# A change to a kernel

A Trainium2 kernel in raw Bass. Each change is traced through the code before it is run; then its result is given, and at the end why.

## The inputs

From the reference program:

~~~python
D_MODEL = 1024
BATCH = 1
SEQ = 256
DEPTH = 1
DEC_BATCH = 1
DEC_SEQ = 64
PAST_LEN = 512
CHUNK = 64
N_META = 16
Q_BLOCK = 128
M_HEADS = 4
M_DK = D_MODEL // M_HEADS
M_DV = D_MODEL // M_HEADS
M_QK = M_HEADS * M_DK
M_V = M_HEADS * M_DV
CONV_W = 4
A_HEADS = 8
NOPE_DIM = 128
ROPE_DIM = 64
V_HEAD = 128
Q_LORA = 3 * D_MODEL // 8
KV_LORA = D_MODEL // 4
ROPE_THETA = 10000.0
ATTN_SCALE = (NOPE_DIM + ROPE_DIM) ** -0.5
N_EXPERTS = 32
TOP_K = 4
D_FF = D_MODEL
SWIGLU_LIMIT = 7.0
SWIGLU_ALPHA = 1.702
MOE_BLOCK = 128
EPS = 1e-6
IN_SIZES = (2 * M_QK, M_V, M_V, M_HEADS, M_HEADS, Q_LORA, KV_LORA, ROPE_DIM, D_MODEL, D_MODEL)
IN_SPLITS = tuple(int(s) for s in np.cumsum(IN_SIZES)[:-1])
D_IN = int(sum(IN_SIZES))
kernel_name = 'hybrid_mlstm_mla_moe_stream_step'
~~~

The reference program's inputs, by name, type and shape:

~~~text
x_prompt: float32 [1, 256, 1024]
x_sample: float32 [1, 64, 1024]
cache_kv_latent: float32 [1, 1, 512, 256]
cache_k_rope: float32 [1, 1, 512, 64]
state_mlstm_C: float32 [1, 1, 4, 256, 256]
state_mlstm_n: float32 [1, 1, 4, 256]
state_mlstm_m: float32 [1, 1, 4]
state_conv: float32 [1, 1, 3, 2048]
meta_tokens: float32 [16, 1024]
g_mix_norm: float32 [1, 1024]
w_in: float32 [1, 1024, 6856]
b_if: float32 [1, 8]
w_conv: float32 [1, 4, 2048]
b_conv: float32 [1, 2048]
g_mh_norm: float32 [1, 1024]
w_proj_a: float32 [1, 1024, 1024]
g_q_norm: float32 [1, 384]
g_kv_norm: float32 [1, 256]
w_uq: float32 [1, 384, 1536]
w_uk: float32 [1, 256, 8, 128]
w_uv: float32 [1, 256, 8, 128]
w_proj_b: float32 [1, 1024, 1024]
w_out: float32 [1, 1024, 1024]
g_ffn_norm: float32 [1, 1024]
w_router: float32 [1, 1024, 32]
b_router: float32 [1, 32]
w_gate_up: float32 [1, 32, 1024, 2048]
b_gate_up: float32 [1, 32, 2048]
w_down: float32 [1, 32, 1024, 1024]
b_down: float32 [1, 32, 1024]
g_final_norm: float32 [1024]
~~~

## The kernel

This version passes the check below. Parts that the changes do not touch are left out, as marked.

~~~python
import concourse.bass as bass
import numpy as np
from concourse import mybir
from contextlib import ExitStack
F32 = mybir.dt.float32
I32 = mybir.dt.int32
U32 = mybir.dt.uint32
ALU = mybir.AluOpType
ACT = mybir.ActivationFunctionType
AX = mybir.AxisListType
D = 1024
KD = D // 128
TS, TM, TX = 64, 16, 256
TP = TM + TX
NT = TS + TP
PAST = 512
ROWS = [(0, 128), (128, 128), (256, NT - 256)]
CHUNKS = [(0, 64), (64, 16)] + [(80 + 64 * c, 64) for c in range(4)]
KEYS = [(64, 128), (192, 128), (320, 16), (0, 64)]
MH, AH = 4, 8
NOPE, ROPE, KVL, QL = 128, 64, 256, 384
NE, TOPK, BLK = 32, 4, 64
MAXB = NE + NT * TOPK // BLK
NB1 = MAXB + 2
# ... lines 25 to 30 left out
for _name, _n in [("ident", 128), ("ones", 128), ("below", 128), ("cos", NT), ("sin", NT), ("swap", 128),
                  ("mask", NT), ("expert", NE), ("block", NB1), ("lane", 1),
                  ("slot", BLK), ("thr", 6), ("pad", 3), ("tok4", 12)]:
# ... lines 34 to 38 left out
VEC_AT = {name: sum(n for _, n in VEC[:j]) for j, (name, _) in enumerate(VEC)}
VEC_N = sum(n for _, n in VEC)
def constants():
# ... lines 42 to 48 left out
    half = ROPE // 2
    pos = np.concatenate([TM + PAST + np.arange(TS), np.arange(TP)]).astype(np.float32)
    freq = np.float32(10000.0) ** (-np.arange(half, dtype=np.float32) / np.float32(half))
# ... lines 52 to 54 left out
    put("swap", np.kron(np.eye(2), np.roll(np.eye(ROPE), half, axis=0)))
# ... lines 56 to 59 left out
    put("expert", np.tile(np.arange(NE), (128, 1)))
    put("block", np.tile(np.arange(NB1), (128, 1)))
    p = np.arange(128)[:, None]
    put("lane", p % 32)
    put("slot", np.tile(np.arange(BLK), (128, 1)))
    put("thr", np.tile(np.array([-1] + [BLK * n for n in range(1, 6)]), (128, 1)))
    first = np.repeat([c0 for c0, _ in ROWS], TOPK)[None, :]
    put("tok4", TOPK * (first + p - NT))
    put("pad", np.concatenate([TOPK * NT + p % BLK, 2 * (TOPK * NT + p % BLK) + p // BLK,
                               np.where(p % BLK, 2 * NT, NT - 1)], axis=1))
    return c
PANELS = [("low", 0), ("kv", 1), ("uq0", 2), ("ukuv", 3), ("qk0", 0), ("qk1", 1), ("qk2", 0), ("uq1", 2), ("qk3", 1),
# ... lines 72 to 78 stand in the diff
            (pair[:, 2 * (TS + TM):2 * NT].rearrange("p (c h t) -> p c h t", c=4, h=2)[:, :, h, :],
             src[:, TS + TM:NT].rearrange("p (c t) -> p c t", c=4))]
FILL_AT = {"q": 0, "ql": 1, 0: 2, 5: 3, 6: 4, 7: 5}
FILL_MLA = [("qk", n) for n in range(1, 16)] + [("v", n) for n in range(8)]
def mla_fill(hp, at):
    if hp == 3:
        at = {6: None, 7: 6}.get(at, at)
    n = 6 * hp + FILL_AT[at] if at in FILL_AT else len(FILL_MLA)
# ... lines 87 to 97 left out
def job_list():
# ... lines 99 to 139 left out
    j += [("out", 0, 0), ("out", 0, 1), ("out", 1, 0), ("x1T", 0, 0), ("x1T", 0, 1), ("out", 1, 1), ("lg", 0)]
    j += [("out", 2, 0), ("x1T", 1, 0), ("x1T", 1, 1), ("out", 2, 1), ("x1T", 2, 0), ("lg", 1), ("x1T", 2, 1)]
    j += [("pos",), ("cntT",), ("lg", 2), ("pend",), ("tab",), ("be",)]
    return j
JOBS = job_list()
JOB = {name: n for n, name in enumerate(JOBS)}
assert len(JOB) == len(JOBS)
def qcol(col):
    return col if col < TS else col + 3
def build(nc, i, o, x_rows_dram, y_rows_dram):
    with ExitStack() as ctx:
        def sb(name, shape, dt=F32):
# ... lines 152 to 170 stand in the diff
        mst = sb("mst", [4, 16])
        wprev = sb("wprev", [128, 4, 6])
        colT = sb("colT", [128, 6, 3, 4])
# ... lines 174 to 199 stand in the diff
        kvrow = r3(r_kv[:, 2016:3296], 4)
        rq = r_kv[:, 3296:3632]
        rk = r_kv[:, 3632:3968]
        sq = r3(r_v[:, 0:5 * NT], 5)
        kr_raw = r_v[0:64, 5 * NT:6 * NT]
        kr_tmp = r_v[0:64, 6 * NT:7 * NT]
        eps_x = r_v[:, 6 * NT:7 * NT]
        r_x = r_v[:, 7 * NT:8 * NT]
        rows4 = r3(r_o[0:4, :], 8)
        R_IG, R_LF, R_B, R_A, R_DN, R_WK = (rows4[:, n, :] for n in range(6))
        R_MX, R_WI = wrow[:, 0, :], wrow[:, 1, :]
        krow = r3(scratch[:, 0:1024], 2)
        vrow = r3(scratch[:, 2048:3076], 2)
        def wib(h):
            return u_pad[:, h, 0:NT] if h < 2 else wib_hi[:, h - 2, :]
        sT = r3(scratch[:, 6792:6920], 2)
        junk = scratch[:, 7048:7304]
        wexp = r3(scratch[:, 7304:7432], 2)
        C = r3(r_c[:, 0:2056], 8)
        num = r_c[:, 2056:3084].rearrange("p (b h e) -> p b h e", b=2, h=2)
        qn = r3(scratch[:, 0:672], 2)
        qlat = r3(scratch[:, 672:2016], 2)
        qr = scratch[0:64, 2016:2688]
        qx = scratch[:, 2688:3024]
        olat = scratch[:, 3360:4704].rearrange("p (r h t) -> p r h t", r=2, h=2)
        prob = [scratch[:, 4704:5280], scratch[:, 5280:5856], r_c[:, 2816:3392]]
        pT = [r3(x, 5) for x in (scratch[:, 5856:6496], scratch[:, 6496:7136], r_c[:, 3392:4032])]
        qtmp = scratch[:, 7648:7984]
        cache_row = r3(r_c[:, 0:1024], 4)
        cache_lat = r3(r_c[:, 1280:2304], 2)
        cache_kr = r_c[0:64, 2304:2816]
        ovT = r3(r_o[:, :], KD)
        mixed = r3(r_kv[:, 0:KD * NT], KD)
# ... lines 233 to 241 stand in the diff
            tab_at[0] += n
            assert tab_at[0] <= 16 * (NT + 3)
            return r_qk[0:rows, a:a + n]
# ... lines 245 to 248 left out
        onehot = small(12 * NE).rearrange("p (t k e) -> p t k e", t=3, k=4)
        chosen = r3(small(3 * NE), 3)
        gate = r3(small(24), 3)
# ... lines 252 to 255 left out
        cmpT = small(NB1, NE)
        idxf = r3(small(2 * NB1), 2)
        idx = r3(small(2 * NB1), 2)
        now = small(2)
        val4 = small(12)
# ... lines 261 to 263 left out
        gmat = r3(small(3 * NE), 3)
# ... lines 265 to 267 left out
        start = small(NE)
        be = small(NB1)
        bei = small(NB1)
# ... lines 271 to 300 stand in the diff
        b_i, b_f, m_first = (vec[0:4, VEC_AT[n]:VEC_AT[n] + 1] for n in ("b_i", "b_f", "state_mlstm_m"))
        banks = [ctx.enter_context(nc.psum_tensor(f"bank{b}", [128, 512], F32)) for b in range(8)]
        bank_full = [sem(f"bank_full{b}") for b in range(8)]
        bank_free = [sem(f"bank_free{b}") for b in range(8)]
        def bank(name):
            return banks[JOB[name] % 8]
        def filled(eng, *name):
            n = JOB[name]
            eng.wait_ge(bank_full[n % 8], n // 8 + 1)
        def taken(eng, *name):
            n = JOB[name]
            eng.wait_ge(bank_free[n % 8], n // 8 + 1)
        ld_const, ld_vec, ld_mem, ld_late, ld_ident, ld_bgu = map(sem, (
            "ld_const", "ld_vec", "ld_mem", "ld_late", "ld_ident", "ld_bgu"))
# ... lines 315 to 320 stand in the diff
        dn_in = [sem(f"dn_in{n}") for n in range(4)]
        (cq_ready, kv_ready, kr_ready, low_v, low_s, conv_done, sig_ready, qk_ready,
         tail_done, pad_set, ones_set, n_set, lg_d, lg_a, gates_x, gates4, wprev_ready, e_ready, q_scaled, hs_v, hs_s,
         hn_ready, q_ready, pmax, pnorm, mix_a, x1_ss, x1_v, x1_s, x2_ready, chosen_set, gate_x, gate_e, moe_tab,
         stored, stored_c) = map(sem, (
# ... lines 326 to 328 left out
             "x1_ss", "x1_v", "x1_s", "x2_ready", "chosen_set", "gate_x", "gate_e", "moe_tab", "stored", "stored_c"))
        m_glu, gates_set, kr_in = sem("m_glu"), sem("gates_set"), sem("kr_in")
        root_set, num_clear = sem("root_set"), sem("num_clear")
        gates_out, mx_in, emat_set, wi_in = sem("gates_out"), sem("mx_in"), sem("emat_set"), sem("wi_in")
        w_rt_set, gT_full, gT_taken = map(sem, ("w_rt_set", "gT_full", "gT_taken"))
        (m_xrow, m_gath, m_xg, m_gt, m_sig, m_hid, m_yrow, m_gate, m_up, m_down, m_store, m_dve, m_pick, m_turn, m_hidT,
         fin_v, fin_ss, fin_s, fin_out, all_out) = map(sem, (
             "m_xrow", "m_gath", "m_xg", "m_gt", "m_sig", "m_hid", "m_yrow", "m_gate", "m_up", "m_down", "m_store",
             "m_dve", "m_pick", "m_turn", "m_hidT", "fin_v", "fin_ss", "fin_s", "fin_out", "all_out"))
        m_rows_in, m_read = sem("m_rows_in"), sem("m_read")
        x_sent, yrow_free = sem("x_sent"), sem("yrow_free")
        nblkT_set, cmpT_set, gates_norm, tab_d, idx_set, table_clear, be_set, idx_now = map(sem, (
            "nblkT_set", "cmpT_set", "gates_norm", "tab_d", "idx_set", "table_clear", "be_set",
            "idx_now"))
        bd_full, bd_free, pool_goes = sem("bd_full"), sem("bd_free"), sem("pool_goes")
        fin_y = [sem(f"fin_y{n}") for n in range(12)]
# ... lines 345 to 351 stand in the diff
        in_at = {"kv": (4488, 256)}
        for n in range(4):
            in_at[f"qk{n}"] = (512 * n, 512)
# ... lines 355 to 360 left out
        for name, p in PANELS:
            if name == "low":
                w_q = pslot(p, 2048).rearrange("p (n k c) -> p n k c", n=2, k=KD)
                loads[name] = []
            elif name in in_at:
                at, n = in_at[name]
                PV[name] = r3(pslot(p, 8 * n), 8)
                loads[name] = [(PV[name], w_in[:, :, at:at + n])]
# ... lines 369 to 382 left out
            slot_sum[p] += 16 * len(loads[name])
            need[name] = slot_sum[p]
        def panel_here(eng, name):
# ... lines 386 to 391 stand in the diff
            for n in range(4):
                ks = slice(2 * n, 2 * n + 2)
                sp.dma_start(first[:, ks, :], i["first"][:, ks, :]).then_inc(ld_first[n], 16)
            def panel(name):
                slot = dict(PANELS)[name]
                for dst, src in loads[name]:
                    sp.dma_start(dst, src).then_inc(slot_in[slot], 16)
# ... lines 399 to 407 left out
            sp.dma_start(b_router_b[:, :], i["b_router"].broadcast_to([128, NE])).then_inc(ld_mem, 16)
# ... lines 409 to 449 left out
            sp.dma_start(x1[64:80, 0, :], i["meta_tokens"]).then_inc(ld_x1, 16)
            sp.dma_start(x1[80:128, 0, :], i["x_prompt"][0, 0:48, :]).then_inc(ld_x1, 16)
            sp.dma_start(x1[:, 1, :], i["x_prompt"][0, 48:176, :]).then_inc(ld_x1, 16)
# ... lines 453 to 460 stand in the diff
            panel("wo0")
# ... lines 462 to 487 stand in the diff
            sp.wait_ge(m_up, 8 * nb)
            for r in range(4):
                if r < 3:
                    sp.wait_ge(m_store, 16 * done[r] + 16)
                else:
                    sp.wait_ge(m_store, 16 * nb)
                for t, (c0, m) in enumerate(ROWS):
# ... lines 495 to 506 left out
        @block.tensor
        def _(pe):
# ... lines 509 to 515 left out
            def group(out, pairs, **kw):
                for n, (l, r) in enumerate(pairs):
                    ins = pe.matmul(out, l, r, start=(n == 0), stop=(n == len(pairs) - 1), **kw)
                return ins
            def turn(out, src):
                return pe.transpose(out, src, ident[0:src.shape[0], 0:src.shape[0]])
            def warm(b, n):
                for _ in range(n):
                    pe.matmul(b[:, 0:128], ident, ident, start=True, stop=True, skip_group_check=True)
            def project(name, panel, at, m, src=xT, kk=KD):
                b = begin(*name)
                end(group(b[0:m, 0:NT], [(PV[panel][:, k, at:at + m], src[:, k, :]) for k in range(kk)]), *name)
            low = [begin("igfr"), begin("cq", 0)]
            pe.wait_ge(root_set, 1)
            for _ in range(9):
                pe.matmul(low[0][:, 0:128], set_ones, set_ones, start=True, stop=True, skip_group_check=True)
            for k in range(KD):
# ... lines 533 to 537 left out
                for n in range(2):
                    ins = pe.matmul(low[n][:, 0:NT], w_first[:, k, 128 * n:128 * n + 128], xg_mix[:, k, :],
                                    start=(k == 0), stop=(k == KD - 1), skip_group_check=True)
# ... lines 541 to 563 left out
            def fill(name):
                if name is None:
                    return
                kind, n = name
# ... lines 568 to 571 left out
            pe.wait_ge(xt_ready, KD)
# ... lines 573 to 581 left out
            def gates_columns():
                pe.wait_ge(gates4, 1)
                b = begin("cols")
                for c, (c0, m) in enumerate(CHUNKS):
                    for q, row in enumerate((R_A, R_DN, R_WK)):
                        at = 12 * c + 4 * q
                        ins = turn(b[0:m, at:at + 4], row[:, c0:c0 + m])
                end(ins, "cols")
            def values_out(hp):
                for c in range(6):
                    taken(pe, "ol", hp, c)
                for h in (0, 1):
                    b = begin("ov", hp, h)
                    at = 128 * (2 * hp + h)
                    end(group(b[:, 0:NT], [(PV["uv"][:, r, at:at + 128], olat[:, r, h, :]) for r in (0, 1)]),
                        "ov", hp, h)
            def keys_back(c):
                c0, m = CHUNKS[c]
                q0 = qcol(c0)
# ... lines 601 to 605 left out
            def values_back(c):
                c0, m = CHUNKS[c]
                q0 = qcol(c0)
# ... lines 609 to 614 left out
                for p in range(2):
                    for j in range(2):
                        for g in range(2):
                            h = p + 2 * g
                            ins = pe.matmul(b[at_heads(g, m), 64 * p:64 * p + m], qk[:, 8 + 2 * h + j, q0:q0 + m],
                                            qk[:, 2 * h + j, q0:q0 + m], start=(j == 0), stop=(j == 1),
                                            skip_group_check=True)
                end(ins, "s", c)
            panel_here(pe, "ukuv")
            for hp in range(4):
                w = f"uq{hp // 2}"
                panel_here(pe, w)
                for h in (0, 1):
                    at = 192 * (2 * (hp % 2) + h)
                    project(("qn", hp, h), w, at, 128, cq, 3)
                b = begin("qr", hp)
                for k in range(3):
                    for h in (0, 1):
                        at = 192 * (2 * (hp % 2) + h) + 128
# ... lines 634 to 658 left out
                def scores(hp, c):
# ... lines 660 to 662 left out
                    parts = [(cache_lat, 0, PAST, cache_kr), (lat, 0, TS, krT)] if c == 0 else \
# ... lines 664 to 714 left out
            def heads_turned(c):
# ... lines 716 to 718 left out
                for k in range(4):
                    src = num[:, c % 2, k // 2, 128 * (k % 2):128 * (k % 2) + 128]
# ... lines 721 to 727 left out
            for c, (c0, m) in enumerate(CHUNKS):
                q0 = qcol(c0)
# ... lines 730 to 821 left out
            def count(t):
                n = ROWS[t][1]
                pe.wait_ge(chosen_set, t + 1)
                pe.matmul(pos[:, NE * t:NE * t + NE], cst("below")[0:n, :], chosen[0:n, t, :], start=(t == 0), stop=True,
                          skip_group_check=True)
                ins = pe.matmul(pos[:, NE * (t + 1):4 * NE].rearrange("p (a e) -> p a e", e=NE), cst("ones")[0:n, :],
                                chosen[0:n, t:t + 1, :].broadcast_to([n, 3 - t, NE]), start=(t == 0), stop=(t == 2),
                                skip_group_check=True)
                if t == 2:
                    end(ins, "pos")
                ins = pe.matmul(cntT[0:NE, 0:1], chosen[0:n, t, :], cst("ones")[0:n, 0:1], start=(t == 0), stop=(t == 2))
# ... lines 833 to 840 left out
            end(group(b[0:NE, 0:1], [(cst("below")[0:NE, 0:NE], nblkT[:, :])]), "pend")
            keep_going(begin("tab"), 5)
            pe.wait_ge(tab_d, 1)
            pairs = [(inslot[0:m, 4 * t + k, :], spread[0:m, 4 * t + k, :]) for t, (_, m) in enumerate(ROWS)
                     for k in range(4)]
            b = begin("tab")
            for n, (l, r) in enumerate(pairs):
                for half_ in range(2):
                    ins = pe.matmul(b[BLK * half_:BLK * half_ + BLK, 0:NB1], l, r, start=(n == 0), stop=(n == len(pairs) - 1),
                                    skip_group_check=True)
# ... lines 851 to 853 left out
            end(group(b[:, 0:NB1], [(cst("ones")[0:NE, :], cmpT[:, :])]), "be")
            def down_bias(b, t, s):
                c0, m = ROWS[t]
                return pe.matmul(b[0:m, :], gateT[:, c0:c0 + m], bd_rows[:, 512 * s:512 * s + 512], start=True, stop=True)
            xt_bank, ht_bank, gate_bank, up_bank, out_bank = (banks[n] for n in range(5))
            def tokens_turned():
                for k in range(8):
                    ins = turn(xt_bank[:, BLK * k:BLK * k + BLK], xrow[:, 128 * k:128 * k + 128])
# ... lines 862 to 867 left out
            def half(bank, t):
                return bank[BLK * t:BLK * t + BLK, :]
            def bias(b):
                pe.wait_ge(m_pick, b + 1)
                for q in range(4):
# ... lines 873 to 892 stand in the diff
                    for s in range(2):
# ... lines 894 to 907 stand in the diff
                pe.wait_ge(gates_set, 1)
                for t, (c0, m) in enumerate(ROWS):
                    ins = turn(xt_bank[0:NE, c0:c0 + m], gmat[0:m, t, :])
# ... lines 911 to 913 left out
            nb = pe.value_load(nbi[0:1, 0:1].bitcast(I32), min_val=NE, max_val=MAXB)
# ... lines 915 to 918 left out
            for k in range(8):
# ... lines 920 to 923 left out
                    for n in range(4):
                        down_bias(banks[4 + n], n // 2, n % 2).then_inc(bd_full, 1)
                if k == 5:
# ... lines 927 to 938 stand in the diff
                pe.wait_ge(m_read, b + 1)
# ... lines 940 to 955 stand in the diff
            hidden_turned(last)
# ... lines 957 to 963 stand in the diff
            def step(ins):
                steps[0] += 1
                ins.then_inc(act_step, 1)
                act.wait_ge(act_step, steps[0])
# ... lines 968 to 971 left out
            def signal(ins, s, v):
                ins.then_inc(s, 1)
                act.wait_ge(s, v)
            def copy(out, src, scale=1.0):
                return act.activation(out, src, ACT.Copy, scale=scale)
# ... lines 977 to 1006 left out
            for n, r in enumerate((rk, rq)):
                signal(act.activation(r, r, ACT.Sqrt), low_s, n + 1)
            def sigmoid_qk(n):
# ... lines 1010 to 1012 left out
                signal(act.activation(sig[:, n % 2, :], qk[:, n, :], ACT.Sigmoid), sig_ready, n + 1)
            act.wait_ge(pad_set, 1)
            def fill(name):
                if name is None:
                    return
                kind, n = name
# ... lines 1019 to 1055 left out
            for hp in range(4):
# ... lines 1057 to 1069 left out
                for c in range(8):
                    if c < 6:
# ... lines 1072 to 1075 left out
                        parts = [(0, PAST), (PAST, TS)] if c == 0 else [(0, CHUNKS[c][0] + m - TS)]
# ... lines 1077 to 1194 left out
            nb = act.value_load(nbi[0:1, 0:1].bitcast(I32), min_val=NE, max_val=MAXB)
# ... lines 1196 to 1201 left out
            with act.Fori(0, nb) as b:
                act.wait_ge(m_gt, b + 1)
                act.activation(sg, gt, ACT.Sigmoid, scale=ALPHA).then_inc(m_sig, 1)
# ... lines 1205 to 1207 left out
                copy(hidT[:, :, :], banks[1][:, :].rearrange("p (j s) -> p j s", j=4)).then_inc(m_hidT, 1)
                act.wait_ge(m_down, 4 * b + 4)
                copy(yrow, banks[4][:, :]).then_inc(m_yrow, 1)
# ... lines 1211 to 1230 left out
        def _(dve):
            steps = [0]
            def step(ins):
                steps[0] += 1
                ins.then_inc(dve_step, 1)
                dve.wait_ge(dve_step, steps[0])
# ... lines 1237 to 1240 left out
            def signal(ins, s, v):
                ins.then_inc(s, 1)
                dve.wait_ge(s, v)
            def ts(out, a, s1, op0, s2=None, op1=ALU.bypass):
                return dve.tensor_scalar(out, a, s1, s2, op0, op1)
            def tt(out, a, b, op):
                return dve.tensor_tensor(out, a, b, op)
# ... lines 1248 to 1302 left out
            def gates_chunk(c):
# ... lines 1304 to 1306 left out
                new = 8 if c == 0 else c + 1
# ... lines 1308 to 1312 left out
            def cols_out():
                filled(dve, "cols")
                p = bank(("cols",))
                def cols(c, g):
                    m, at, heads = CHUNKS[c][1], 12 * c, slice(0, 4) if g == 0 else slice(2, 4)
# ... lines 1318 to 1336 left out
            def fill(name):
                if name is None:
                    return
                kind, n = name
# ... lines 1341 to 1358 left out
            for hp in range(4):
# ... lines 1360 to 1384 left out
                for c in range(9):
                    if c < 6:
                        u, m = 6 * hp + c, CHUNKS[c][1]
                        s = st[0:2 * m, u % 3, :]
                        parts = [PAST, TS] if c == 0 else [CHUNKS[c][0] + m - TS]
# ... lines 1390 to 1433 left out
            def weigh(c):
                c0, m = CHUNKS[c]
                q0 = qcol(c0)
# ... lines 1437 to 1505 left out
            step(dve.memset(gate[:, 2, :], 0.0))
            step(dve.memset(gsum[:, 0:3], 1.0))
            signal(dve.memset(onehot[:, 2, :, :], 0.0), table_clear, 1)
# ... lines 1509 to 1514 left out
            def x1_scale(t):
# ... lines 1516 to 1518 left out
                signal(ts(r, r, 1.0 / D, ALU.mult, EPS, ALU.add), x1_v, t + 1)
                dve.wait_ge(x1_s, t + 1)
                step(dve.reciprocal(r, r))
            def x2_rows(t):
                m = ROWS[t][1]
                signal(stt(x2[0:m, t, :], x1[0:m, t, :], ss[0:m, 8 + t:9 + t], g_ffn_b[0:m, :], ALU.mult, ALU.mult),
                       x2_ready, t + 1)
            def choose(t):
                m = ROWS[t][1]
                filled(dve, "lg", t)
                take(stt(logit[0:m, t, :], bank(("lg", t))[0:m, 0:NE], ss[0:m, 8 + t:9 + t], b_router_b[0:m, :],
                         ALU.mult, ALU.add), "lg", t)
# ... lines 1531 to 1533 left out
                step(tt(onehot[0:m, t, :, :], cst("expert")[0:m, :].unsqueeze(1).broadcast_to([m, 4, NE]),
                        topif[0:m, t, 0:4].unsqueeze(2).broadcast_to([m, 4, NE]), ALU.is_equal))
                signal(dve.tensor_reduce(chosen[0:m, t, :], onehot[0:m, t, :, :].rearrange("p k e -> p e k"),
                                         AX.X, ALU.add), chosen_set, t + 1)
# ... lines 1538 to 1544 stand in the diff
            x2_rows(0)
            out_rows(1)
            x1_scale(1)
            x2_rows(1)
# ... lines 1549 to 1557 left out
            thr = cst("thr")
            take(tt(cmp6[0:NE, 0, :], bank(("cntT",))[0:NE, 0:1].broadcast_to([NE, 6]), thr[0:NE, :], ALU.is_gt), "cntT")
            signal(dve.tensor_reduce(nblkT, cmp6[0:NE, 0, :], AX.X, ALU.add), nblkT_set, 1)
            step(tt(cmp6, pos[:, 3 * NE:4 * NE].unsqueeze(2).broadcast_to([128, NE, 6]),
                    thr.unsqueeze(1).broadcast_to([128, NE, 6]), ALU.is_gt))
            step(dve.tensor_reduce(nblk, cmp6, AX.X, ALU.add))
            step(dve.tensor_tensor_scan(pend, cst("ones")[:, 0:NE], nblk, 0.0, ALU.mult, ALU.add))
            step(tt(start, pend, nblk, ALU.subtract))
            take(stt(posm, start.unsqueeze(1).broadcast_to([128, 3, NE]), float(BLK),
                     pos[:, 0:3 * NE].rearrange("p (t e) -> p t e", t=3), ALU.mult, ALU.add), "pos")
            step(tt(prod, onehot, posm.unsqueeze(2).broadcast_to([128, 3, 4, NE]), ALU.mult))
            step(dve.tensor_reduce(dest, prod, AX.X, ALU.add))
            d12 = dest.rearrange("p t k -> p (t k)")
            step(ts(blkc, d12, 1.0 / BLK, ALU.mult, -0.4921875, ALU.add))
# ... lines 1572 to 1585 stand in the diff
            take(tt(pendT, bank(("pend",))[0:NE, 0:1], nblkT, ALU.add), "pend")
            signal(ts(cmpT, cst("block", NE), pendT, ALU.is_ge), cmpT_set, 1)
            step(ts(start[0:1, :], start[0:1, :], 1.0, ALU.subtract, 0.0, ALU.max))
            step(dve.tensor_copy(firsti[0:1, :].bitcast(I32), start[0:1, :]))
            step(dve.tensor_copy(nbi[0:1, 0:1].bitcast(I32), pend[0:1, NE - 1:NE]))
            filled(dve, "tab")
            tab = bank(("tab",))
            step(ts(idxf[0:BLK, 0, :], tab[0:BLK, 0:NB1], cst("pad", BLK)[:, 0:1], ALU.add, 0.25, ALU.mult))
            step(ts(idxf[0:BLK, 0, :], idxf[0:BLK, 0, :], -0.375, ALU.add, 12582912.0, ALU.add))
            step(ts(idxf[0:BLK, 0, :], idxf[0:BLK, 0, :], 12582912.0, ALU.subtract, cst("pad", BLK)[:, 2:3], ALU.min))
            signal(dve.tensor_copy(idx[0:BLK, 0, :].bitcast(U32), idxf[0:BLK, 0, :]), idx_set, 1)
            filled(dve, "be")
            take(ts(be, bank(("be",))[:, 0:NB1], float(NE - 1), ALU.min), "be")
            signal(dve.tensor_copy(bei[0:1, :].bitcast(I32), be[0:1, :]), moe_tab, 1)
            dve.wait_ge(stored, 16 * 6)
            lane = cst("lane").broadcast_to([128, BLK])
            signal(ts(pick, lane, be[:, 0:1], ALU.is_equal), m_pick, 1)
            take(ts(idxf[:, 1, :], tab[:, 0:NB1], 2.0, ALU.mult, cst("pad")[:, 1:2], ALU.add), "tab")
            signal(dve.tensor_copy(idx[:, 1, :].bitcast(U32), idxf[:, 1, :]), idx_set, 2)
            for t in range(3):
# ... lines 1606 to 1613 stand in the diff
                x = x1[0:m, t, 512 * s:512 * s + 512]
                dve.wait_ge(bd_full, n + 1)
                signal(tt(x, banks[4 + n % 4][0:m, :], x, ALU.add), bd_free, n + 1)
            step(tt(later, turn_of.unsqueeze(2).broadcast_to([128, 3, 4, 4]),
                    cst("block")[:, 0:4].unsqueeze(1).unsqueeze(3).broadcast_to([128, 3, 4, 4]), ALU.is_equal))
            step(tt(later, later, gate[:, :, 0:4].unsqueeze(2).broadcast_to([128, 3, 4, 4]), ALU.mult))
# ... lines 1620 to 1626 stand in the diff
                dve.wait_ge(m_up, 8 * b + 8)
                ts(up, banks[3][:, :], LIMIT, ALU.min, -LIMIT, ALU.max).then_inc(m_read, 1)
                dve.wait_ge(m_sig, b + 1)
                dve.wait_ge(m_gt, b + 1)
                tt(gt, gt, sg, ALU.mult).then_inc(m_dve, 1)
# ... lines 1632 to 1641 stand in the diff
                ins = stt(x1[0:m, t, :], y_turn(t, r), gate_by[0:m, t, r:r + 1], x1[0:m, t, :], ALU.mult, ALU.add)
                if r < 3:
                    step(ins)
                else:
                    signal(ins, fin_sum, t + 1)
            def fin_mean(t):
                m = ROWS[t][1]
                r = ss[0:m, 12 + t:13 + t]
                dve.wait_ge(fin_ss, t + 1)
                signal(ts(r, r, 1.0 / D, ALU.mult, EPS, ALU.add), fin_v, t + 1)
            def fin_scale(t):
                m = ROWS[t][1]
# ... lines 1654 to 1659 stand in the diff
                    add_turn(t, r)
            add_turn(0, 3)
            add_turn(1, 3)
            fin_mean(0)
# ... lines 1664 to 1669 left out
        @block.gpsimd
        def _(pool):
            pool.memset(u_pad[:, :, 67:70], 0.0).then_inc(pad_set, 1)
# ... lines 1673 to 1675 left out
            for k in range(KD):
                pool.tensor_tensor(xT[:, k, :], xg_mix[:, k, :], r_x, ALU.mult).then_inc(xt_ready, 1)
            def store(dst, src, s=stored):
                pool.dma_start(dst, src).then_inc(s, 16)
            for t, (c0, m) in enumerate(KEYS):
# ... lines 1681 to 1687 left out
            def gate_rows_out():
                pool.wait_ge(gates4, 1)
                pool.dma_start(y_rows_dram[0:8, 0:NT].rearrange("(q h) t -> h q t", q=2), wrow[:, :, :]).then_inc(gates_out, 16)
                pool.wait_ge(gates_out, 16)
                for g in range(2):
                    pool.dma_start(emat[64 * g:64 * g + 64, :, :],
                                   y_rows_dram[2 * g:2 * g + 2, 0:NT].unsqueeze(0).broadcast_to([64, 2, NT])).then_inc(mx_in, 16)
                pool.dma_start(wib_hi[:, :, :], y_rows_dram[6:8, 0:NT].unsqueeze(0).broadcast_to([128, 2, NT])).then_inc(wi_in, 16)
            for n in range(16):
# ... lines 1697 to 1699 left out
                pool.tensor_copy(tail[:, 0, :, n], u_pad[:, n % 2, 64:67])
                pool.tensor_copy(tail[:, 1, :, n], u_pad[:, n % 2, 339:342]).then_inc(tail_done, 1)
            pool.wait_ge(tail_done, 16)
            pool.wait_ge(qk_ready, 16)
            pool.dma_start(u_pad[:, :, 0:NT], y_rows_dram[4:6, 0:NT].unsqueeze(0).broadcast_to([128, 2, NT])
# ... lines 1705 to 1728 left out
            for t, (c0, m) in enumerate(ROWS):
                pool.wait_ge(x2_ready, t + 1)
# ... lines 1731 to 1739 left out
            nb = pool.value_load(nbi[0:1, 0:1].bitcast(I32), min_val=NE, max_val=MAXB)
            pool.sem_inc(yrow_free, 1)
# ... lines 1742 to 1744 left out
            with pool.Fori(0, nb) as b:
# ... lines 1746 to 1763 left out
                pool.sem_inc(yrow_free, 1)
            pool.wait_ge(m_store, 16 * nb)
            pool.wait_ge(m_xrow, 16 * nb + 32)
# ... lines 1767 to 1817 left out
~~~

## The check

Each version is built for the chip and then run in the instruction-level simulator with its race detector on. The run must end, and the outputs must be finite and agree with the reference within bounds. A version can fail by a data race, a semaphore race, a deadlock, NaN or inf, wrong values, a read of memory that it has not written, or a refusal by the build. The simulator fills memory that was never written with NaN and refuses most reads of bytes that still belong to an earlier tile.

## Change 1, to the kernel above

~~~diff
--- before.py
+++ after.py
@@ -72,7 +72,10 @@
           ("v0", 0), ("v1", 1), ("g2", 2), ("o0", 0), ("o1", 1), ("pb0", 0), ("g3", 1), ("pb1", 2), ("g0", 0), ("pa0", 1),
           ("g1", 2), ("pa1", 0), ("wo0", 1), ("wo1", 2)]
 SLOT = 4096
-UPSLOT, DNSLOT = [4, 5, 3, 0], [1, 2]
+PIECE, HOMES = 2048, 16
+USE = [("up", 0), ("down", 0), ("down", 1), ("down", 2), ("up", 1), ("down", 3)] + [("up", k) for k in range(2, 8)]
+def home(e, n):
+    return (12 * e + n) % HOMES
 def by_chunk(pair, h, src):
     return [(pair[:, TS * h:TS * h + TS], src[:, 0:TS]),
             (pair[:, 2 * TS + TM * h:2 * TS + TM * h + TM], src[:, TS:TS + TM]),
@@ -152,19 +155,23 @@
             return ctx.enter_context(nc.sbuf_tensor(name, shape, dt))
         def sem(name):
             return ctx.enter_context(nc.semaphore(name))
-        ring = sb("ring", [128, 6 * SLOT])
-        r_xt = sb("r_xt", [128, KD * NT])
-        r_o = sb("r_o", [128, KD * NT])
-        r_kv = sb("r_kv", [128, 3968])
+        def r3(ap, a):
+            return ap.rearrange("p (a b) -> p a b", a=a)
+        ring = sb("ring", [128, HOMES * PIECE])
+        spare = ring[:, 12 * PIECE:HOMES * PIECE]
+        r_xt, r_v, r_o = (spare[:, KD * NT * n:KD * NT * (n + 1)] for n in range(3))
+        stage = sb("stage", [128, 4, 1024])
+        r_kv = stage[:, :, :].rearrange("p a b -> p (a b)")[:, 0:3968]
         r_qk = sb("r_qk", [128, 16 * (NT + 3)])
-        r_v = sb("r_v", [128, KD * NT])
+        r_rt = sb("r_rt", [128, 256])
         r_c = sb("r_c", [128, 4112])
         const = sb("const", [128, CONST_N])
         bgu = sb("bgu", [128, 512])
         vec = sb("vec", [128, VEC_N])
         b_router_b = sb("b_router_b", [128, NE])
-        u_pad = sb("u_pad", [128, 2, NT + 6])
-        sig = sb("sig", [128, 2, NT + 3])
+        usig = sb("usig", [128, 4 * NT + 18])
+        u_pad = r3(usig[:, 0:2 * NT + 12], 2)
+        sig = r3(usig[:, 2 * NT + 12:4 * NT + 18], 2)
         tail = sb("tail", [128, 2, 3, 16])
         tailrow = sb("tailrow", [96, 128])
         ss = sb("ss", [128, 16])
@@ -174,26 +181,25 @@
         hs = sb("hs", [128, 8, 2])
         nrow = sb("nrow", [8, 2, 128])
         st = sb("st", [128, 3, 8])
-        wrow = sb("wrow", [4, 2, NT])
-        emat = sb("emat", [128, 2, NT])
-        wib_hi = sb("wib_hi", [128, 2, NT])
+        rowt = sb("rowt", [128, 2048])
+        emat = r3(rowt[:, 0:2 * NT], 2)
+        wib_hi = r3(rowt[:, 2 * NT:4 * NT], 2)
+        wrow = r3(rowt[0:4, 4 * NT:6 * NT], 2)
         def cst(name, rows=128):
             at, n = CONST_AT[name]
             return const[0:rows, at:at + n]
-        def r3(ap, a):
-            return ap.rearrange("p (a b) -> p a b", a=a)
         ident = cst("ident")
-        scratch = ring[:, 4 * SLOT:6 * SLOT]
+        scratch = ring[:, 0:2 * SLOT]
         first = r3(scratch[:, 0:KD * (NT + 256)], KD)
         x_raw, w_first = first[:, :, 0:NT], first[:, :, NT:NT + 256]
         xg_mix = r3(scratch[:, KD * (NT + 256):KD * (NT + 256) + KD * NT], KD)
         x_sq = r_qk[:, 0:KD * NT]
         set_ones = scratch[:, 2 * SLOT - 128:2 * SLOT]
-        bd_rows = r_v[0:NE, 0:1024]
+        bd_rows = rowt[0:NE, 1024:2048]
         xT = r3(r_xt[:, :], KD)
         qk = r3(r_qk[:, :], 16)
         vT = r3(r_v[:, :], KD)
-        oT = r3(ring[:, 3 * SLOT:3 * SLOT + KD * NT], KD)
+        oT = r3(ring[:, 2 * SLOT:2 * SLOT + KD * NT], KD)
         cq = r3(r_kv[:, 0:1008], 3)
         lat = r3(r_kv[:, 1008:1680], 2)
         krT = r_kv[0:64, 1680:2016]
@@ -233,9 +239,9 @@
         x1 = r3(r_c[:, 0:3072], 3)
         x2 = r3(r_qk[:, 0:3072], 3)
         x1T = r3(r_o[:, :], KD)
-        g_ffn_b = r_v[:, 1216:2240]
-        g_fin_b = r_xt[:, 0:1024]
-        w_rt = r3(r_xt[:, 1024:1280], KD)
+        g_ffn_b = rowt[:, 0:1024]
+        g_fin_b = rowt[:, 0:1024]
+        w_rt = r3(r_rt[:, :], KD)
         tab_at = [3072]
         def small(n, rows=128):
             a = tab_at[0]
@@ -271,30 +277,25 @@
         nbi = small(2)
         firsti = small(NE)
         pick = small(BLK)
-        inslot = r3(r_kv[:, 0:12 * BLK], 12)
-        inblk = r3(r_kv[:, 1536:1536 + 12 * NB1], 12)
-        spread = r3(r_o[:, 384:384 + 12 * NB1], 12)
-        prod = r_o[:, 0:384].rearrange("p (t k e) -> p t k e", t=3, k=4)
-        cmp6 = r_v[:, 2240:2240 + NE * 6].rearrange("p (e n) -> p e n", n=6)
-        xg = r3(r_kv[:, 0:512], 8)
-        hidT = r3(r_kv[:, 512:1024], 4)
-        gt = r_kv[:, 1024:1536]
-        up = r_kv[:, 2048:2560]
-        sg = r_o[:, 0:512]
-        gateT = r_o[0:NE, 2048:2048 + NT]
-        hid = r_v[:, 0:512]
-        xrow = r_v[0:BLK, 1216:2240]
-        yrow = r_xt[:, 1280:1792]
-        def up_w(k):
-            at = UPSLOT[k // 2] * SLOT + 2 * D * (k % 2)
-            return ring[:, at:at + 2 * D]
+        inslot = r3(usig[:, 0:12 * BLK], 12)
+        spread = r3(r_c[:, 3072:3072 + 12 * NB1], 12)
+        prod = usig[:, 768:1152].rearrange("p (t k e) -> p t k e", t=3, k=4)
+        prod_g = r_c[:, 3072:3456].rearrange("p (t k e) -> p t k e", t=3, k=4)
+        cmp6 = r_c[:, 3920:3920 + NE * 6].rearrange("p (e n) -> p e n", n=6)
+        xg = r3(r_qk[:, 0:512], 8)
+        hidT = r3(r_qk[:, 512:1024], 4)
+        gt = r_qk[:, 1024:1536]
+        up = r_qk[:, 1536:2048]
+        sg = r_qk[:, 2048:2560]
+        hid = r_qk[:, 2560:3072]
+        gateT = r_c[0:NE, 3584:3584 + NT]
+        xrow = usig[0:BLK, 0:1024]
+        yrow = r_c[:, 3072:3584]
+        def piece(e, n):
+            return ring[:, PIECE * home(e, n):PIECE * home(e, n) + PIECE]
         def y_turn(t, r):
-            n = 3 * r + t
-            at = 4 * SLOT + D * n if n < 8 else 3 * SLOT + D * (n - 8)
+            at = D * (3 * r + t)
             return ring[0:ROWS[t][1], at:at + D]
-        def dn_w(j):
-            at = DNSLOT[j // 2] * SLOT + 2 * D * (j % 2)
-            return ring[:, at:at + 2 * D].rearrange("p (s f) -> p s f", s=2)
         V_GMIX, V_BCONV, V_WCONV, V_GMH, V_GQ, V_GKV, V_N0, V_GFFN = (VEC_AT[n] for n in (
             "g_mix_norm", "b_conv", "w_conv", "g_mh_norm", "g_q_norm", "g_kv_norm", "state_mlstm_n", "g_ffn_norm"))
         convst = r3(vec[:, VEC_AT["state_conv"]:VEC_AT["state_conv"] + 48], 3)
@@ -315,6 +316,7 @@
         ld_first = [sem(f"ld_first{n}") for n in range(4)]
         ld_w_q, xg_even, xg_odd, sq_odd, sq_sum, x_var, x_root, xt_ready = map(sem, (
             "ld_w_q", "xg_even", "xg_odd", "sq_odd", "sq_sum", "x_var", "x_root", "xt_ready"))
+        ld_fin, staged = sem("ld_fin"), sem("staged")
         ld_cache, ld_x1, ld_C, stored_kv = sem("ld_cache"), sem("ld_x1"), sem("ld_C"), sem("stored_kv")
         slot_in = [sem(f"slot_in{n}") for n in range(4)]
         up_in = [sem(f"up_in{n}") for n in range(8)]
@@ -345,7 +347,8 @@
         fin_sum = sem("fin_sum")
         dve_step, act_step = sem("dve_step"), sem("act_step")
         def pslot(slot, n):
-            return ring[:, slot * SLOT:slot * SLOT + n]
+            at = SLOT * (3 + slot if slot < 3 else 2)
+            return ring[:, at:at + n]
         w_in = i["w_in"][0].rearrange("(k p) c -> p k c", p=128)
         sq_w = {n: i[w][0].rearrange("(k p) c -> p k c", p=128)
                 for n, w in (("pa", "w_proj_a"), ("pb", "w_proj_b"), ("wo", "w_out"))}
@@ -386,6 +389,12 @@
             eng.wait_ge(slot_in[dict(PANELS)[name]], need[name])
         gu = i["w_gate_up"][0].rearrange("e (k p) f -> p e k f", p=128)
         dn = i["w_down"][0].rearrange("e (j p s) f -> p e j (s f)", p=128, s=2)
+        def experts_of(eng, b):
+            e, e1 = (eng.value_load(bei[0:1, bass.ds(eng.snap(b + n), 1)].bitcast(I32), min_val=0, max_val=NE - 1)
+                     for n in (0, 1))
+            def four(expert, n):
+                return ring[:, bass.ds(eng.snap((3 * expert + n) % 4 * (4 * PIECE)), 4 * PIECE)]
+            return (None, None, four(e, 2)), (four(e1, 0), four(e1, 1)), e, e1
         block = ctx.enter_context(nc.Block())
         @block.sync
         def _(sp):
@@ -453,8 +462,12 @@
             sp.dma_start(x1[0:80, 2, :], i["x_prompt"][0, 176:256, :]).then_inc(ld_x1, 16)
             sp.dma_start(g_ffn_b, i["g_ffn_norm"].broadcast_to([128, D])).then_inc(ld_late, 16)
             sp.dma_start(bd_rows, i["b_down"][0]).then_inc(ld_late, 16)
+            def gate_up_in(e, k, src):
+                sp.dma_start(piece(e, k), src).then_inc(up_in[k], 16)
+            def down_in(e, j, src):
+                sp.dma_start(piece(e, 8 + j), src).then_inc(dn_in[j], 16)
             for k in range(4):
-                sp.dma_start(up_w(k), gu[:, 0, k, :]).then_inc(up_in[k], 16)
+                gate_up_in(0, k, gu[:, 0, k, :])
             filled(sp, "g", 3)
             panel("pa1")
             filled(sp, "ya", 3)
@@ -462,26 +475,43 @@
             filled(sp, "g", 7)
             panel("wo1")
             sp.dma_start(w_rt, i["w_router"][0].rearrange("(k p) e -> p k e", p=128)).then_inc(ld_late, 16)
-            sp.dma_start(g_fin_b, i["g_final_norm"].rearrange("(a d) -> a d", a=1).broadcast_to([128, D])
-                         ).then_inc(ld_late, 16)
             filled(sp, "ya", 7)
             for k in range(4, 8):
-                sp.dma_start(up_w(k), gu[:, 0, k, :]).then_inc(up_in[k], 16)
+                gate_up_in(0, k, gu[:, 0, k, :])
             filled(sp, "out", 2, 0)
             filled(sp, "out", 2, 1)
             for j in range(4):
-                sp.dma_start(dn_w(j).rearrange("p s f -> p (s f)"), dn[:, 0, j, :]).then_inc(dn_in[j], 16)
+                down_in(0, j, dn[:, 0, j, :])
+            for k in range(4):
+                if k == 2:
+                    filled(sp, "lg", 2)
+                sp.wait_ge(up_in[k], 16)
+                gate_up_in(1, k, gu[:, 1, k, :])
+            sp.wait_ge(x2_ready, 3)
+            sp.dma_start(g_fin_b, i["g_final_norm"].rearrange("(a d) -> a d", a=1).broadcast_to([128, D])
+                         ).then_inc(ld_fin, 16)
             sp.wait_ge(moe_tab, 1)
-            with sp.Fori(1, NE) as e:
-                before = sp.value_load(firsti[0:1, bass.ds(e, 1)].bitcast(I32), min_val=0, max_val=MAXB)
-                for k in range(8):
-                    sp.wait_ge(m_up, before * 8 + k + 1)
-                    sp.dma_start(up_w(k), gu[:, bass.ds(e, 1), k, :].rearrange("p a f -> p (a f)")
-                                 ).then_inc(up_in[k], 16)
+            def last_block(e):
+                return sp.value_load(firsti[0:1, bass.ds(e + 1, 1)].bitcast(I32), min_val=0, max_val=MAXB)
+            def expert_in(e, phase, first_k=0):
+                old, before = last_block(e - 2) if first_k == 0 else None, last_block(e - 1)
+                for k in range(first_k, 8):
+                    if k < 4:
+                        sp.wait_ge(m_down, old * 4 + k + 1)
+                    else:
+                        sp.wait_ge(m_up, before * 8 + k - 3)
+                    sp.wait_ge(up_in[k], 16 * e)
+                    gate_up_in(phase, k, gu[:, bass.ds(e, 1), k, :].rearrange("p a f -> p (a f)"))
                 for j in range(4):
-                    sp.wait_ge(m_down, before * 4 + j + 1)
-                    sp.dma_start(dn_w(j).rearrange("p s f -> p (s f)"),
-                                 dn[:, bass.ds(e, 1), j, :].rearrange("p a f -> p (a f)")).then_inc(dn_in[j], 16)
+                    sp.wait_ge(m_up, before * 8 + j + 5)
+                    sp.wait_ge(dn_in[j], 16 * e)
+                    down_in(phase, j, dn[:, bass.ds(e, 1), j, :].rearrange("p a f -> p (a f)"))
+            expert_in(1, 1, 4)
+            expert_in(2, 2)
+            expert_in(3, 3)
+            with sp.Fori(0, NE // 4 - 1) as n:
+                for phase in range(4):
+                    expert_in(sp.snap(4 * n + 4 + phase), phase)
             nb = sp.value_load(nbi[0:1, 0:1].bitcast(I32), min_val=NE, max_val=MAXB)
             done = [sp.value_load(firsti[0:1, NE - 3 + r:NE - 2 + r].bitcast(I32), min_val=0, max_val=MAXB)
                     for r in range(3)]
@@ -873,20 +903,25 @@
                     pe.matmul(half(gate_bank if q < 2 else up_bank, q % 2), pick[32 * q:32 * q + 32, :],
                               bgu[32 * q:32 * q + 32, :],
                               start=True, stop=False, skip_group_check=True)
-            def gate_up(k, e):
-                pe.wait_ge(up_in[k], 16 * e + 16)
-                w = up_w(k)
+            def gate_up(k, left, right):
+                parts = (left, right)
                 if k < 7:
                     for q in range(4):
                         ins = pe.matmul(half(gate_bank if q < 2 else up_bank, q % 2), xg[:, k, :],
-                                        w[:, 512 * q:512 * q + 512], start=False, stop=False, skip_group_check=True)
+                                        parts[q % 2](q // 2), start=False, stop=False, skip_group_check=True)
                     ins.then_inc(m_up, 1)
                     return
-                for bank_, q0, done in ((gate_bank, 0, m_gate), (up_bank, 2, m_up)):
+                for bank_, g, done in ((gate_bank, 0, m_gate), (up_bank, 1, m_up)):
                     for t in range(2):
-                        ins = pe.matmul(half(bank_, t), xg[:, 7, :], w[:, 512 * (q0 + t):512 * (q0 + t) + 512],
-                                        start=False, stop=True, skip_group_check=True)
+                        ins = pe.matmul(half(bank_, t), xg[:, 7, :], parts[t](g), start=False, stop=True,
+                                        skip_group_check=True)
                     ins.then_inc(done, 1)
+            def fixed(e, n):
+                p = piece(e, n)
+                return [lambda g, t=t: p[:, 1024 * g + 512 * t:1024 * g + 512 * t + 512] for t in range(2)]
+            def moving(fours, n, u):
+                w, s = fours[n // 4][:, PIECE * (n % 4):PIECE * (n % 4) + PIECE], stage[:, u % 4, :]
+                return [lambda g: w[:, 1024 * g:1024 * g + 512], lambda g: s[:, 512 * g:512 * g + 512]]
             def hidden_turned(b):
                 pe.wait_ge(m_hid, b + 1)
                 for j in range(2):
@@ -894,14 +929,12 @@
                         at = 128 * (2 * j + s)
                         ins = turn(ht_bank[:, at:at + 128], hid[:, 256 * j + s:256 * j + 256:2])
                 ins.then_inc(m_turn, 1)
-            def down(j, e):
-                pe.wait_ge(dn_in[j], 16 * e + 16)
-                w = dn_w(j)
-                h = j // 2
+            def down(j, left, right):
+                h, parts = j // 2, (left, right)
                 for s in range(2):
                     for t in range(2):
                         ins = pe.matmul(half(out_bank, t), hidT[:, 2 * (j % 2) + s, BLK * h:BLK * h + BLK],
-                                        w[:, s, 512 * t:512 * t + 512], start=(j == 0 and s == 0),
+                                        parts[t](s), start=(j == 0 and s == 0),
                                         stop=(j == 3 and s == 1), skip_group_check=True)
                 ins.then_inc(m_down, 1)
             def gates_turned():
@@ -927,12 +960,12 @@
                     pe.wait_ge(bd_free, 2)
                     for n in range(4, 6):
                         down_bias(banks[n], n // 2, n % 2).then_inc(bd_full, 1)
-                gate_up(k, 0)
+                pe.wait_ge(up_in[k], 16)
+                gate_up(k, *fixed(0, k))
             pe.wait_ge(bd_free, 6)
             last = pe.snap(nb - 1)
             with pe.Fori(0, last) as b:
-                e = pe.value_load(bei[0:1, bass.ds(b, 1)].bitcast(I32), min_val=0, max_val=NE - 1)
-                e1 = pe.value_load(bei[0:1, bass.ds(pe.snap(b + 1), 1)].bitcast(I32), min_val=0, max_val=NE - 1)
+                own, new, _, _ = experts_of(pe, b)
                 pe.wait_ge(m_xrow, 16 * b + 32)
                 pe.sem_inc(m_rows_in, 1)
                 tokens_turned()
@@ -940,16 +973,15 @@
                 bias(b + 1)
                 hidden_turned(b)
                 pe.wait_ge(m_xg, b + 2)
-                gate_up(0, e1)
-                pe.wait_ge(m_hidT, b + 1)
-                pe.wait_ge(yrow_free, b + 1)
-                down(0, e)
-                down(1, e)
-                down(2, e)
-                gate_up(1, e1)
-                down(3, e)
-                for k in range(2, 8):
-                    gate_up(k, e1)
+                for u, (kind, n) in enumerate(USE):
+                    if u == 1:
+                        pe.wait_ge(m_hidT, b + 1)
+                        pe.wait_ge(yrow_free, b + 1)
+                    pe.wait_ge(staged, 12 * b + u + 1)
+                    if kind == "up":
+                        gate_up(n, *moving(new, n, u))
+                    else:
+                        down(n, *moving(own, 8 + n, u))
             pe.wait_ge(m_xrow, 16 * nb + 16)
             pe.sem_inc(m_rows_in, 1)
             tokens_turned()
@@ -957,7 +989,8 @@
             pe.wait_ge(m_hidT, nb)
             pe.wait_ge(yrow_free, nb)
             for j in range(4):
-                down(j, NE - 1)
+                pe.wait_ge(dn_in[j], 16 * NE)
+                down(j, *fixed(NE - 1, 8 + j))
         @block.scalar
         def _(act):
             steps = [0]
@@ -1538,7 +1571,7 @@
                 signal(ts(gate[0:m, t, 0:4], top[0:m, t, 0:4], top[0:m, t, 0:1], ALU.subtract), gate_x, t + 1)
             out_rows(0)
             dve.wait_ge(ld_mem, 16)
-            dve.wait_ge(ld_late, 64)
+            dve.wait_ge(ld_late, 48)
             g_ffn = vec[:, V_GFFN:V_GFFN + 8].unsqueeze(2).broadcast_to([128, 8, NE])
             signal(tt(w_rt, w_rt, g_ffn, ALU.mult), w_rt_set, 1)
             x1_scale(0)
@@ -1572,14 +1605,14 @@
             step(ts(blkc, blkc, 12582912.0, ALU.add))
             step(ts(blkc, blkc, 12582912.0, ALU.subtract))
             step(stt(slotc, blkc, -float(BLK), d12, ALU.mult, ALU.add))
-            step(tt(inblk, cst("block").unsqueeze(1).broadcast_to([128, 12, NB1]),
+            step(tt(spread, cst("block").unsqueeze(1).broadcast_to([128, 12, NB1]),
                     blkc.unsqueeze(2).broadcast_to([128, 12, NB1]), ALU.is_equal))
             step(tt(later, dest.unsqueeze(3).broadcast_to([128, 3, 4, 4]), dest.unsqueeze(2).broadcast_to([128, 3, 4, 4]),
                     ALU.is_gt))
             step(dve.tensor_reduce(turn_of, later, AX.X, ALU.add))
             step(tt(val4, cst("tok4"), slotc, ALU.subtract))
             step(tt(val4, val4, turn_of.rearrange("p t k -> p (t k)"), ALU.add))
-            step(tt(spread, inblk, val4.unsqueeze(2).broadcast_to([128, 12, NB1]), ALU.mult))
+            step(tt(spread, spread, val4.unsqueeze(2).broadcast_to([128, 12, NB1]), ALU.mult))
             signal(tt(inslot, cst("slot").unsqueeze(1).broadcast_to([128, 12, BLK]),
                       slotc.unsqueeze(2).broadcast_to([128, 12, BLK]), ALU.is_equal), tab_d, 1)
             filled(dve, "pend")
@@ -1606,8 +1639,8 @@
                 dve.wait_ge(gate_e, t + 1)
             step(dve.reciprocal(gsum[:, 0:3], gsum[:, 0:3]))
             step(tt(gate[:, :, 0:4], gate[:, :, 0:4], gsum[:, 0:3].unsqueeze(2).broadcast_to([128, 3, 4]), ALU.mult))
-            step(tt(prod, onehot, gate[:, :, 0:4].unsqueeze(3).broadcast_to([128, 3, 4, NE]), ALU.mult))
-            signal(dve.tensor_reduce(gmat, prod.rearrange("p t k e -> p t e k"), AX.X, ALU.add), gates_set, 1)
+            step(tt(prod_g, onehot, gate[:, :, 0:4].unsqueeze(3).broadcast_to([128, 3, 4, NE]), ALU.mult))
+            signal(dve.tensor_reduce(gmat, prod_g.rearrange("p t k e -> p t e k"), AX.X, ALU.add), gates_set, 1)
             for n in range(6):
                 t, s = n // 2, n % 2
                 m = ROWS[t][1]
@@ -1620,7 +1653,7 @@
             step(dve.tensor_reduce(gate_by, later, AX.X, ALU.add))
             nb = dve.value_load(nbi[0:1, 0:1].bitcast(I32), min_val=NE, max_val=MAXB)
             dve.wait_ge(moe_tab, 1)
-            with dve.Fori(0, nb) as b:
+            def glu(b):
                 dve.wait_ge(m_gate, b + 1)
                 ts(gt, banks[2][:, :], LIMIT, ALU.min).then_inc(m_gt, 1)
                 ts(pick, lane, be[:, bass.ds(dve.snap(b + 1), 1)], ALU.is_equal).then_inc(m_pick, 1)
@@ -1632,10 +1665,36 @@
                 dve.wait_ge(m_read, b + 1)
                 dve.wait_ge(m_dve, b + 1)
                 stt(hid, up, 1.0, gt, ALU.add, ALU.mult).then_inc(m_hid, 1)
+            def stage_right(b, u, own, new, e, e1):
+                kind, n = USE[u]
+                if kind == "up":
+                    dve.wait_ge(up_in[n], 16 * e1 + 16)
+                    src = new[n // 4]
+                else:
+                    dve.wait_ge(dn_in[n], 16 * e + 16)
+                    src = own[2]
+                if u >= 4:
+                    was, m = USE[u - 4]
+                    if was == "up":
+                        dve.wait_ge(m_up, 8 * b + m + 9)
+                    else:
+                        dve.wait_ge(m_down, 4 * b + m + 1)
+                src = r3(src[:, PIECE * (n % 4):PIECE * (n % 4) + PIECE], 4)[:, 1:4:2, :]
+                dve.tensor_copy(r3(stage[:, u % 4, :], 2), src).then_inc(staged, 1)
+            last = dve.snap(nb - 1)
+            with dve.Fori(0, last) as b:
+                glu(b)
+                own, new, e, e1 = experts_of(dve, b)
+                for u in range(12):
+                    stage_right(b, u, own, new, e, e1)
+                dve.wait_ge(staged, 12 * b + 12)
                 dve.wait_ge(m_hid, b + 1)
                 dve.wait_ge(m_pick, b + 2)
                 dve.wait_ge(moe_tab, 1)
                 dve.nop()
+            glu(last)
+            dve.wait_ge(m_hid, nb)
+            dve.wait_ge(m_pick, nb + 1)
             def add_turn(t, r):
                 m = ROWS[t][1]
                 dve.wait_ge(fin_y[3 * r + t], 16)
@@ -1654,6 +1713,7 @@
                 r = ss[0:m, 12 + t:13 + t]
                 dve.wait_ge(fin_s, t + 1)
                 step(dve.reciprocal(r, r))
+                dve.wait_ge(ld_fin, 16)
                 signal(stt(x1[0:m, t, :], x1[0:m, t, :], r, g_fin_b[0:m, :], ALU.mult, ALU.mult), fin_out, t + 1)
             for r in range(3):
                 for t in range(3):
~~~

### Trace

1. Hunks in order.
- UPSLOT/DNSLOT become PIECE=2048, HOMES=16, `USE` and `home`.
- Ring grows to 16 pieces. r_xt, r_v and r_o become ring views; r_kv aliases `stage`. u_pad and sig join `usig`; emat, wib_hi and wrow join `rowt`.
- scratch moves to ring 0:8192, oT to 8192. bd_rows, g_ffn_b and g_fin_b go to rowt, w_rt to r_rt.
- MoE buffers move to usig, r_c and r_qk; y_turn becomes linear.
- Semaphores ld_fin and staged are new; pslot is remapped; `experts_of` is added.
- SP prefetches expert 1, then streams in phases of four.
- PE takes left halves from the ring and right halves from stage.
- DVE: ld_late 64→48, spread formed in place, prod_g, `glu`, `stage_right`, an ld_fin wait.

2. Space, in floats per partition. NT=336, NB1=55. ring 32768, stage 4096, r_qk 5424, r_rt 256, r_c 4112, const 1693, bgu 512, usig 1362, rowt 2048: 52271. b_router_b, tail, tailrow, ss, mst, wprev, colT, hs, nrow and st add 32+96+128+16+16+24+72+16+256+24=680, giving 52951, or 211804 bytes. VEC's widths are left out. Its named fields suggest 8+16+64+8+3+2+8+8+48+3=168, which gives 53119, or 212476 bytes. The Trainium skill's SBUF page gives about 208 KiB usable, 212992 bytes. A few hundred bytes remain, so it fits tightly, with VEC's true size unseen.

3. Do the remapped panels still meet the expert 0 homes in the old pattern? Old up pairs sat in slots 4, 5, 3, 0 and down in 1, 2. Now up 0..3 are homes 0..3 = scratch. Up 4, 5 are 8192:12288 = pslot(3). Up 6, 7 are 12288:16384 = pslot(0). Down is 16384:24576 = slots 1 and 2. The pairing is identical, so the retained `filled` waits protect the same contents.

4. Expert 1 up 0..3: home (12+k)%16 = 12..15. r_xt is 24576:27264, r_v to 29952, r_o to 32640. Homes 12 and 13 end at 28672, inside r_v; home 14 starts on r_v and reaches r_o at 29952. The DMA for k=0, 1 follows `filled(sp, "out", 2, 1)`. xT's projections are earlier PE jobs, and w_rt, g_fin_b, hid, xrow and yrow have all left these regions. k=2 follows `filled(sp, "lg", 2)`, the last x1T reader. Old spread, prod, sg and gateT in r_o are moved. Printed lines leave no later user.

5. rowt: emat 0:672, wib_hi 672:1344, wrow 1344:2016 on four rows. g_ffn_b and bd_rows are issued after x1 row tile 2, whose r_c bytes 2048:3072 cover num's last chunk. Weights from emat and wib precede that num. The waits in 409–449 are left out; nothing printed contradicts the order. g_fin_b overwrites g_ffn_b after `sp.wait_ge(x2_ready, 3)`, which the last g_ffn_b reader signals. DVE waits `ld_fin, 16` before reading it. bd_rows, at 1024:2048, is untouched.

6. ld_late: remaining increments printed are g_ffn_b, bd_rows and w_rt, 48 in all. The DVE wait of 48 matches. Any PE wait in the left-out lines is not visible.

7. Routing scratch. spread is r_c 3072:3732, cmp6 is 3920:4112, exactly the end. prod is usig 768:1152, beside inslot 0:768. Can prod_g or the first gather destroy PE's inputs? Both follow `filled(dve, "tab")`: prod_g in DVE order, and the gather's index through `idx_set`. gateT 3584:3920 overlaps spread, but it is made after gates_set, hence later. yrow 3072:3584 overlaps prod_g, whose reduction signals gates_set long before the first m_down. xrow overlaps prod in usig, already reduced to dest under a step. This closes.

8. xg..hid occupy r_qk 0:3072, which is x2. The tables begin at 3072, so they are clear. xg is filled from a gathered xrow, and the gather reads the DRAM rows that x2's stores produce, so the stores must have ended first. The exact Pool wait is left out. The DVE also holds `stored, 16 * 6` before the MoE loop. mixed in stage is read by PE before the out jobs fill, ahead of any staging.

9. Slot reuse in SP. firsti[e+1] = start[e+1]-1 is the last block of expert e.
- e=1, k=4: home 0 held expert 0 up 0; the wait is m_up before*8+1. Down j: home 4+j held up 4+j; the wait is before*8+j+5. Right.
- e=2, k=0: home 8 held expert 0 down 0; the wait is m_down old*4+1 with old=last_block(0). k=4: home 12 held expert 1 up 0; right. Down: homes 0..3 held expert 1 up 4..7; right.
- e=3: up at 4..11, down at 12..15. 4n+4+phase runs 4..31, and 48%16=0 makes the phase valid.
- e=31: home 4, predecessors as in e=3.
Does DVE still read a released piece? PE waits staged for it before incrementing m_up or m_down, so the release covers both readers.

10. Semaphore meetings: two DMAs on up_in[k] could overlap, but `sp.wait_ge(up_in[k], 16 * e)` and the dn_in twin stop that. dn_in for e+1 may climb while DVE asks 16e+16, but only once that value is already complete. No mixed count can meet the wait.

11. Dynamic address: (3e+q)%4*8192 equals PIECE*((12e+4q)%16). For e=1, q=0: 24576, home 12. For e=2, q=2: 8%4=0, home 0, right. The largest start plus 8192 is 32768, in bounds. own[2] is indexed by (8+n)//4=2. Source groups 1 and 3 of 512 are the right halves for g=0, 1, and stage 512*g receives them. Gate/up used q=2g+t, and down used 1024s+512t; both match.

12. Stage reuse. u=4 waits for up 0 of block b+1: m_up 8b+9, right. u=5 waits down 0, 4b+1. u=8 (up 4) waits up 1, 8b+10. u=11 waits up 3, 8b+12. For u=0..3 in the next trip the old users are up 4..7; `glu` waits m_up 8b+8 first, which is all of them. For b=0 no staging came before.

13. Deadlock? In trip b, DVE's glu needs m_gate b+1 and m_up 8b+8, made by block 0's fixed pass or the prior trip. It produces m_pick b+2, m_read and m_hid, which PE wants before its first staged wait. Then staging runs four ahead of PE. DVE at the last block of expert e-1 wants expert e's up. SP loaded k<4 after expert e-2's downs and k≥4 after m_up of block last_block(e-1), made in the previous trip. Down waits likewise. Every expert has a block, since thr begins at -1. No cycle. Staged reaches 12(nb-1), PE's loop has the same length, and the final down uses fixed homes 12..15 with dn_in 16*32.

14. Tail: glu(last) reads be column nb ≤53, below 55. y_turn covers homes 0..5. Homes 0..3 held expert 30's down, used before the last up; homes 4 and 5 held expert 31's up 0, 1. `sp.wait_ge(m_up, 8 * nb)` covers all; expert 31's down sits at 12..15.

15. Operands: tensor_copy is SBUF fp32 with one input. Matmul moving operands are 512 contiguous fp32 columns with partition step intact. Whether the expression lowering or register supply objects is a builder matter that printed lines do not show.

16. Weighing: no fault was met. The riskiest access is the overwriting of a piece that DVE still copies, closed by staged→PE→m_up/m_down→SP. Remaining risk lies in SBUF space and unseen users of the ring-backed r_xt, r_v and r_o. The forecast is a pass.

Verdict before the run: it passes the check (chance of passing: 77 in 100).

### Result

The version passed the check. It also gave the right result on a Trainium2 chip.

## Why change 1 passed

A near version failed with a semaphore race:

~~~text
SemaphoreRace: PE (I-3032) waits for semaphore $148 up_in4 >= 16, which can be met by SP (I-125) (incremented it to 16) and also by SP (I-157) (incremented it to 32): on hardware the wait may pass after either.
~~~

From that version to this one:

~~~diff
--- before.py
+++ after.py
@@ -483,8 +483,8 @@
             for j in range(4):
                 down_in(0, j, dn[:, 0, j, :])
-            for k in (0, 1):
-                gate_up_in(1, k, gu[:, 1, k, :])
-            filled(sp, "lg", 2)
-            for k in (2, 3):
+            for k in range(4):
+                if k == 2:
+                    filled(sp, "lg", 2)
+                sp.wait_ge(up_in[k], 16)
                 gate_up_in(1, k, gu[:, 1, k, :])
             sp.wait_ge(x2_ready, 3)
@@ -501,7 +501,9 @@
                     else:
                         sp.wait_ge(m_up, before * 8 + k - 3)
+                    sp.wait_ge(up_in[k], 16 * e)
                     gate_up_in(phase, k, gu[:, bass.ds(e, 1), k, :].rearrange("p a f -> p (a f)"))
                 for j in range(4):
                     sp.wait_ge(m_up, before * 8 + j + 5)
+                    sp.wait_ge(dn_in[j], 16 * e)
                     down_in(phase, j, dn[:, bass.ds(e, 1), j, :].rearrange("p a f -> p (a f)"))
             expert_in(1, 1, 4)
~~~

The easiest place to break was a load count. Each `up_in[k]` and `dn_in[j]` is raised by 16 for every expert, while waits ask for exact totals.

In the near version, SP loaded expert 1's piece 4 after only `sp.wait_ge(m_up, before * 8 + k - 3)`, which for k = 4 is `before * 8 + 1`. If expert 0 has one block, `before` is 0, so PE's first `gate_up` releases the load. PE has not yet reached its own wait for up_in4 at 16. Nothing made SP wait for expert 0's load of piece 4, so two loads could be in flight on one semaphore. The message shows this: `up_in4 >= 16` can be met by I-125 or by I-157, likely the expert 0 and expert 1 loads.

The rule behind the message, for equal DMA increments on one semaphore like these: an increment that the wait does not count must be ordered after that wait or after the increments that the wait counts. The DMA page gives the chip's reason: early engine completions of a second DMA can fill the first one's count.

`sp.wait_ge(up_in[k], 16 * e)` and `sp.wait_ge(dn_in[j], 16 * e)` close it. The next load starts only once the earlier total is complete. `sp.wait_ge(up_in[k], 16)` does the same for expert 1's first four pieces. These waits depend only on earlier loads, so they add no cycle.

The trace in hindsight. Step 10 decided it, quoting `sp.wait_ge(up_in[k], 16 * e)` and its dn_in twin. Step 16 ranked the overwriting of a piece that DVE still copies as riskiest; the near run shows the load count was the place that failed. One detail of step 5 is false, without effect on its conclusion: `r_c` 2048:3072 are float columns, not bytes, and `num`'s last chunk runs to 3084, so row tile 2 overlaps it but does not cover its last 12 columns.

Step 2's VEC width was a guess; the successful build settles that the kernel fits. Steps 4, 5 and 8 leaned on left-out lines for the last users of the ring views, for emat and wib_hi against the rowt loads, and for Pool's wait before the first gather. The check found no fault there, and the chip run gave the right result. The pass also settles step 15's doubt about lowering and registers.

To carry over. When one semaphore counts successive DMA loads and prefetch is moved earlier, check that each new load is ordered after the full count of the previous load on that semaphore, or after the waits for that count; the wait that frees the buffer may give neither.
